# A change to a kernel

A Trainium2 kernel in Tile. Each change is traced through the code before it is run; then its result is given, and at the end why.

## The inputs

From the reference program:

~~~python
D_MODEL = 1024
BATCH = 1
SEQ = 256
DEPTH = 1
CHUNK = 64
N_META = 16
BLOCK = math.gcd(N_META, CHUNK)
N_MIXERS = 2
N_LAYERS_A = (DEPTH + N_MIXERS - 1) // N_MIXERS
N_LAYERS_B = DEPTH // N_MIXERS
EPS = 1e-6
D_FF = 2816
A_HEADS = 8
A_DK = D_MODEL // 2 // A_HEADS
A_DV = D_MODEL // A_HEADS
A_CONV = 4
A_QK = A_HEADS * A_DK
A_V = A_HEADS * A_DV
A_COLS = 2 * A_QK + 2 * A_V + 2 * A_HEADS
B_HEADS = 8
B_DK = 128
B_DV = D_MODEL // B_HEADS
B_F = B_HEADS * B_DK
B_I = B_HEADS * B_DV
B_COLS = 2 * B_F + 2 * B_I
DEPTH_2 = 2
N_A_LAYERS = DEPTH_2 // 2
N_B_LAYERS = DEPTH_2 - N_A_LAYERS
NEG_INF = -1e30
GDN_QK_HEADS = 8
GDN_V_HEADS = 16
GDN_HEAD_DIM = 128
GDN_QK_DIM = GDN_QK_HEADS * GDN_HEAD_DIM
GDN_V_DIM = GDN_V_HEADS * GDN_HEAD_DIM
GDN_CONV_DIM = 2 * GDN_QK_DIM + GDN_V_DIM
GDN_IN_DIM = GDN_CONV_DIM + GDN_V_DIM + 2 * GDN_V_HEADS
GDN_CONV_WIDTH = 4
GDN_CHUNK = 64
SWA_Q_HEADS = 16
SWA_KV_HEADS = 4
SWA_GROUP = SWA_Q_HEADS // SWA_KV_HEADS
SWA_WINDOW = 128
def setup_inputs(seed=0):
    out = dict(first_inputs(seed))
    for name, value in second_inputs(seed + 1).items():
        if name != "x":
            out[name + "_2"] = value
    return out
def setup_inputs(seed=0):
    import zlib
    import numpy as np
    out = dict(_drawn_inputs(seed))
    spreads = {}
    factors = {'a_conv_b': 3.451,
     'a_norm_w_2': 4.205,
     'a_out_norm_w_2': 6.774,
     'kv_norm_w_2': 8.0,
     'b_norm_w_2': 8.0,
     'b_sinks_2': 197.091,
     'ffn_norm_w_2': 4.184,
     'ffn_conv_b_2': 4.063,
     'final_norm_w_2': 22.533,
     'rel_bias_table_2': 3.201}
    for name, (base, spread) in spreads.items():
        noise = np.random.default_rng([zlib.crc32(name.encode()), seed]).standard_normal(out[name].shape)
        drawn = base * np.exp(spread * noise) if base else spread * noise
        out[name] = jnp.asarray(drawn.astype(out[name].dtype))
    for name, factor in factors.items():
        out[name] = (out[name] * factor).astype(out[name].dtype)
    return out
~~~

## The kernel

This version passes the check below. Parts that the changes do not touch are left out, as marked.

~~~python
import math
from contextlib import ExitStack, contextmanager
import numpy as np
import concourse.bass as bass
import concourse.tile as tile
from concourse import mybir
from concourse._compat import with_exitstack
F32 = mybir.dt.float32
F32R = mybir.dt.float32r
I32 = mybir.dt.int32
AF = mybir.ActivationFunctionType
ALU = mybir.AluOpType
AX = mybir.AxisListType
PSUM = bass.MemoryType.PSUM
DRAM = bass.MemoryType.DRAM
D = 1024
KD = 8
NM = 16
SEQ = 256
TT = NM + SEQ
KF = 22
EPS = 1e-6
NEG = -1e30
G_COL = 0
AC_W = 96
AC_B = AC_W + 32
GC_W = AC_B + 8
FC_W = GC_W + 128
FC_B = FC_W + 2 * 132
# ... lines 30 to 38 stand in the diff
NKC = 512
class Weave:
    def __init__(self, pe, dve):
        self.pe, self.fill_dve = pe, dve
        self.now = self.dve = self.block = self.pool = 0.0
        self.done, self.fillers, self.chains, self.active, self.delayed = set(), [], [], [], []
        self.free = [0.0] * 8
    def mark(self, *name):
        self.done.add(name)
    def work(self, d, after=0.0):
        self.dve = max(self.dve, self.now + after) + d
        return self.dve
    def later(self, gen, t):
        self.delayed.append([t, gen])
    def gate(self, depth):
        while self.now < self.free[-depth]:
            yield self.free[-depth]
    def step(self):
        while self.fillers:
            try:
                r = next(self.fillers[0])
            except StopIteration:
                self.fillers.pop(0)
                return True
            self.block = 1e9
            if r is None:
                self.now += self.pe
                self.work(self.fill_dve)
                return True
            if isinstance(r, float):
# ... lines 69 to 72 left out
    def advance(self, c, pool):
        try:
            cost, lat, d = next(c[1])
            self.now += cost
            c[0] = (self.work(d) if d else self.now) + lat
        except StopIteration:
            pool.remove(c)
    def need(self, name):
        while name not in self.done:
            ready = [c for c in self.delayed if c[0] <= self.now]
            if ready:
                self.advance(ready[0], self.delayed)
            elif not self.step():
                self.now = min([c[0] for c in self.delayed] + [self.block])
    def run(self, conc):
        while self.chains or self.active or self.delayed or self.fillers:
            for c in list(self.chains):
                if len(self.active) < conc and all(d in self.done for d in c[0]):
                    self.active.append([self.now, c[1]])
                    self.chains.remove(c)
            pick = None
            for pool in (self.delayed, self.active):
                for c in pool:
                    if pick is None and c[0] <= self.now:
                        pick = (c, pool)
            if pick is not None:
                self.advance(*pick)
            elif not self.step():
                self.now = min([c[0] for c in self.delayed + self.active] + [self.block])
@with_exitstack
def stack_kernel(ctx, tc, w, xt, cols, rows, gw, baw, rel, kc, kb, out):
    nc = tc.nc
    V, S, P_, T_ = nc.vector, nc.scalar, nc.gpsimd, nc.tensor
    const = ctx.enter_context(tc.tile_pool(name="const", bufs=1))
    wraw = ctx.enter_context(tc.tile_pool(name="wraw", bufs=4))
    wspl = ctx.enter_context(tc.tile_pool(name="wspl", bufs=5))
    act_p = ctx.enter_context(tc.tile_pool(name="act", bufs=1))
    wk = ctx.enter_context(tc.tile_pool(name="wk", bufs=2))
    sm = ctx.enter_context(tc.tile_pool(name="sm", bufs=2))
    pp = ctx.enter_context(tc.tile_pool(name="pp", bufs=1, space=PSUM))
    rot = [0]
    def ps_mm(tag=None):
        if tag is None:
            rot[0] += 1
            tag = "st" if rot[0] % 3 == 0 else "mm"
        return pp.tile([128, 512], F32, name=tag, tag=tag, bufs=2 if tag == "st" else 4)
    def ps_ax():
        return pp.tile([128, 512], F32, name="ax", tag="ax", bufs=2)
    def after(first, then):
# ... lines 122 to 127 stand in the diff
    whole = {}
    def in_extra(u):
        return state["extra"] is not None and u < state["end"] and u % 8 in (1, 4, 7)
    def load_half(u, raw=None):
        if raw is None:
            raw = whole.get(u)
            if raw is None:
                raw = wraw.tile([128, 1024], F32, name="raw", tag="raw")
            lastw[0] = nc.sync.dma_start(out=raw, in_=w[u // 2, :, (u % 2) * 1024:(u % 2) * 1024 + 1024])
        if u in whole:
            state["half"][u] = (raw, None, None)
            return
        pool = state["extra"] if in_extra(u) else wspl
        hi = pool.tile([128, 1024], F32R, name="whi", tag="whi")
        lo = pool.tile([128, 1024], F32R, name="wlo", tag="wlo")
        for c in ((0, 512), (512, 1024)):
            S.copy(hi[:, c[0]:c[1]], raw[:, c[0]:c[1]])
        for c in ((0, 512), (512, 1024)) if u == 0 else ((0, 1024),):
            V.tensor_tensor(out=lo[:, c[0]:c[1]], in0=raw[:, c[0]:c[1]], in1=hi[:, c[0]:c[1]].bitcast(F32),
                            op=ALU.subtract)
        state["half"][u] = (hi, lo, pool)
    @contextmanager
    def more_weights(first, tiles):
        with tc.tile_pool(name="wx", bufs=3) as pool:
            state["extra"], state["end"] = pool, (first + tiles) // 8
            yield
            state["extra"] = None
    def ahead(cur, want):
        while state["next"] < NH and state["next"] <= want:
            u = state["next"]
            extra = in_extra(u)
            live = [v for v in range(cur, u) if state["half"][v][2] is (state["extra"] if extra else wspl)]
# ... lines 160 to 163 left out
    def wtile(base, i):
        t = base + i
        hf = t // 8
        u = hf
# ... lines 168 to 171 left out
        ahead(hf, u)
        hi, lo, _ = state["half"][hf]
        c = (t % 8) * 128
        return hi[:, c:c + 128], None if lo is None else lo[:, c:c + 128]
# ... lines 176 to 188 left out
    for u in range(1, 4):
        raws.append(wraw.tile([128, 1024], F32, name="raw", tag="raw"))
# ... lines 191 to 211 left out
    def mm3(ps, wt, x, first, last):
        hi, lo = wt
        xhh, xll = x
        T_.matmul(ps, hi, xhh, start=first, stop=False)
        T_.matmul(ps, hi, xll, start=False, stop=False)
        lastmm[0] = T_.matmul(ps, lo, xhh, start=False, stop=last)
# ... lines 218 to 222 left out
    def proj(base, nm, kt, rhs, T, evac, group=0, mid=None, pss=None):
        m = 0
        if group:
# ... lines 226 to 235 left out
            if mid is not None:
# ... lines 237 to 255 left out
    def warm(ps, n, dep=None):
        for _ in range(n):
            ins = T_.matmul(ps[:, 0:128], ones, ones, start=True, stop=True)
            if dep is not None:
                after(dep, ins)
    class Norm:
# ... lines 262 to 266 left out
        def add(self, src, warm=True):
            a = self.acc[:, :self.T]
            if self.pe is not None:
# ... lines 270 to 277 left out
            else:
# ... lines 279 to 282 left out
                else:
                    self.last = sq
# ... lines 285 to 288 left out
        def finish(self, half=False, act=True, fill=(0, 0)):
# ... lines 290 to 296 left out
            if pa is None:
                pa = ps_ax()
                for src in (self.acc, self.last):
                    for i, o in enumerate(offs):
                        ins = T_.matmul(pa[:, i:i + 1], src[:, o:o + 128], ones[:, 0:1],
                                        start=src is self.acc and i == 0, stop=src is self.last and i == n - 1)
                if fill[0]:
                    warm(pw, fill[0], ins)
# ... lines 305 to 314 left out
            for i, o in enumerate(offs):
                wd = NM if (T == TT and i == 0) else 128
                ins = T_.transpose(pb[:, o:o + wd], rt[:wd, i:i + 1].to_broadcast([wd, 128]), ident[:wd, :wd])
            if fill[1]:
                warm(pw, fill[1], ins)
# ... lines 320 to 344 left out
    def down(base, kt, rhs, T, t0, post, fin, group=0, pss=None):
        if post is None:
# ... lines 347 to 365 left out
    def ffn(base, T, t0, rb, conv, post, fin, group=4, gi=None):
        with tc.tile_pool(name="hid", bufs=1) as hp, more_weights(base, 66 * KD):
# ... lines 368 to 370 left out
            def evac(m, ps):
# ... lines 372 to 375 left out
                if conv is None:
# ... lines 377 to 397 left out
            proj(base, 2 * KF, KD, xrhs(t0), T, evac, group=group, mid=None if gi is None else lambda: rescale(gi, t0, rb))
# ... lines 399 to 411 left out
    nc.gpsimd.dma_start(out=rowt, in_=bass.AP(tensor=rows.tensor, offset=rows.offset, ap=[[0, 128], [1, 64]]))
# ... lines 413 to 425 left out
    def lnsig(x, n, pool, dep=None):
# ... lines 427 to 429 left out
        ins = S.activation(out=e, in_=a, func=AF.Exp, scale=-1.0)
        if dep is not None:
            after(dep, ins)
# ... lines 433 to 448 left out
    with tc.tile_pool(name="ml", bufs=1) as mp, tc.tile_pool(name="mw", bufs=2) as mq, more_weights(base, 32 * KD):
# ... lines 450 to 545 left out
        def exp_after(ins):
            after(lastsilu[0], ins)
# ... lines 548 to 617 left out
            if i % 2 == 0:
                ogp(4 + i // 2)
                if i < 6:
                    sc(i // 2 + 1)
            if i:
                fin_head(i - 1)
        fin_head(7)
        base += 24 * KD
        down(base, 8, lambda k: (hh[:, k, :], hl[:, k, :]), SEQ, NM, (3, False), fin, group=4)
        base += 8 * KD
    _, rb = n2.finish()
    gdr = ctx.enter_context(tc.tile_pool(name="gdr", bufs=1, space=DRAM))
    UG = 4 * 129 * 32
    ud = [gdr.tile([16, UG], F32, name=f"ud{i}") for i in range(2)]
    xyd = [gdr.tile([64, 32, 64], F32, name=f"xyd{i}") for i in range(2)]
    n3 = []
    gv = ctx.enter_context(ExitStack())
    gvp = gv.enter_context(tc.tile_pool(name="gv", bufs=1))
    gx_ = gvp.tile([128, 4096], F32, name="gx", tag="Vn")
    xg = gx_[:, 0:2048].rearrange("p (k t) -> p k t", k=KD)
    u0 = base // 8 + 66
    whole.update({u0: gx_[:, 2048:3072], u0 + 1: gx_[:, 3072:4096], u0 + 2: None, u0 + 3: None})
    def fin(m):
        S.activation(out=xg[:, m, :], in_=h[:, m, NM:], func=AF.Identity, scale=gcol(6, m))
        if m == 0:
            n3.append(Norm(SEQ, True))
        n3[0].add(h[:, m, NM:])
    ffn(base, SEQ, NM, rb, None, (5, True), fin)
    base += 66 * KD
    _, rb = n3[0].finish()
    n4 = Norm(SEQ)
    with tc.tile_pool(name="gd", bufs=1) as gp, tc.tile_pool(name="gw", bufs=2) as gq:
        def unit():
            return gp.tile([128, SEQ], F32, name="u1k", tag="u1k", bufs=55)
        def unit_r():
            return gp.tile([128, SEQ], F32R, name="u1k", tag="u1k", bufs=55)
        Vn = gvp.tile([128, 2, 16, 128], F32, name="Vn", tag="Vn")
        bat = unit()
        nc.gpsimd.dma_start(out=bat, in_=baw.rearrange("p a b -> p (a b)"))
        pss = ps_mm("mm")
        qT, kT = {}, {}
        def conv4(c, ps, scaled=True):
            if not scaled:
                zr = wk.tile([128, TT], F32, name="zr", tag="sq", bufs=3)[:, :SEQ]
                V.tensor_tensor(out=zr, in0=ps, in1=rb[:, :SEQ], op=ALU.mult)
                ps = zr
            wc = lambda tap: colt[:, GC_W + tap * 32 + c:GC_W + tap * 32 + c + 1]
            y = wk.tile([128, TT], F32, name="gy", tag="fu0", bufs=3)[:, :SEQ]
            S.activation(out=y, in_=ps, func=AF.Copy, scale=wc(3))
            for d in (1, 2, 3):
                V.scalar_tensor_tensor(out=y[:, d:], in0=ps[:, :SEQ - d], scalar=wc(3 - d), in1=y[:, d:],
# ... lines 669 to 675 stand in the diff
                return ps_mm()
            nfill[0] += 1
            return ps_mm("st") if nfill[0] % 3 else ps_ax()
        tanh0 = [None]
        def tanh_silu(dst, y):
            t = wk.tile([128, TT], F32, name="vs", tag="fu1", bufs=2)[:, :SEQ]
            tanh0[0] = S.activation(out=t, in_=y, func=AF.Tanh, scale=0.5)
            V.scalar_tensor_tensor(out=dst, in0=t, scalar=1.0, in1=y, op0=ALU.add, op1=ALU.mult)
        def ev_qk(m, ps):
            y = conv4((m + 8) % 16, ps, m >= 4)
# ... lines 686 to 694 stand in the diff
            yield 0.0, 1.0, 0.0
            for i in range(2):
                T_.matmul(pss[:, i * 16 + m:i * 16 + m + 1], sq[:, i * 128:i * 128 + 128], ones[:, 0:1],
                          start=True, stop=True)
            fill.mark("q", m)
            yield 0.43, 0.0, 0.0
        def qkp(m):
            late = ("g",) in fill.done
            yield from fill.gate(3)
            ps = ps_fill(late)[:, :SEQ]
            b0 = base + pos["kq"[m // 8], m % 8] * KD
            for k in range(KD):
                mm3(ps, wtile(b0, k), xrhs(NM)(k), k == 0, k == KD - 1)
                yield
            ev_qk(m, ps)
        def vp(m):
            late = ("g",) in fill.done
            yield from fill.gate(3)
            ps = ps_fill(late)[:, :SEQ]
            b0 = base + pos["v", m] * KD
            for k in range(KD):
                mm3(ps, wtile(b0, k), xrhs(NM)(k), k == 0, k == KD - 1)
# ... lines 717 to 725 stand in the diff
            pt = ps_ax()
            for i in range(2):
                T_.transpose(pt[:, i * 128:i * 128 + 128], y[:, i * 128:i * 128 + 128], ident)
            for i in range(2):
                S.activation(out=Vn[:, i, m, :], in_=pt[:, i * 128:i * 128 + 128], func=AF.Copy,
                             scale=nkh[:, i, m // 2:m // 2 + 1])
            fill.mark("v", m)
            yield 0.43, 0.0, 0.0
        bar = gp.tile([32, SEQ], F32, name="bar")
        bab = gp.tile([128, 2, 32], F32, name="bab")
        def first():
            pss4 = [ps_mm()[:, :SEQ] for _ in range(4)]
            for k in range(KD):
                for j in range(4):
                    t = 4 * k + j
                    T_.matmul(pss4[j], wtile(base, t)[0], xg[:, k, :], start=k == 0, stop=k == KD - 1)
            psb = ps_ax()
            for k in range(KD):
                T_.matmul(psb[:32, :SEQ], bat[:, 32 * k:32 * k + 32], xg[:, k, :], start=k == 0, stop=k == KD - 1)
            V.tensor_tensor(out=bar, in0=psb[:32, :SEQ], in1=rb[:32, :SEQ], op=ALU.mult)
            rescale(6, NM, rb)
            for j in range(4):
                ev_qk(j, pss4[j])
        def gates():
            yield 0.0, 0.8, 0.0
            pbt = ps_ax()
            for i in range(2):
                T_.transpose(pbt[:, i * 32:i * 32 + 32], bar[:, i * 128:i * 128 + 128], ident[:32, :32])
            V.tensor_copy(bab, pbt[:, 0:64].rearrange("p (a b) -> p a b", a=2))
            yield 0.2, 0.3, 0.2
            fill.mark("b")
        ssk = gp.tile([128, 2, 8], F32, name="ssk")
        nq2 = gp.tile([128, 2, 8], F32, name="nq2")
        nk = gp.tile([128, 2, 8], F32, name="nk")
        nkh = gp.tile([128, 2, 8], F32, name="nkh")
        rk2 = gp.tile([128, 2, 8], F32, name="rk2")
        ax_ = gp.tile([128, 2, 16], F32, name="ax_")
        ea = gp.tile([128, 16], F32, name="ea")
        gg = gp.tile([128, 2, 16], F32, name="gg")
        bt = gp.tile([128, 2, 16], F32, name="bt")
        cc = gp.tile([128, 2, 16], F32, name="cc")
        cn = gp.tile([128, 2, 16], F32, name="cn")
        gc = gp.tile([128, 2, 16], F32, name="gc")
        gx = gp.tile([128, 16], F32, name="gx")
        def norms():
            psv = pss[:, 0:32].rearrange("p (a b) -> p a b", a=2)
            V.tensor_scalar(out=ssk, in0=psv[:, :, 0:8], scalar1=4.0 * EPS, scalar2=None, op0=ALU.add)
            sskf = ssk.rearrange("p a b -> p (a b)")
            rk = rsqrt_dve(sskf, 16, gp)
            V.tensor_tensor(out=nk.rearrange("p a b -> p (a b)"), in0=sskf, in1=rk, op=ALU.mult)
            V.tensor_scalar(out=nkh, in0=nk, scalar1=0.5, scalar2=None, op0=ALU.mult)
            V.reciprocal(rk2.rearrange("p a b -> p (a b)"), sskf)
            fill.mark("n")
            yield 0.0, 0.0, 2.4
        def norms_q():
            psv = pss[:, 0:32].rearrange("p (a b) -> p a b", a=2)
            V.tensor_scalar(out=nq2, in0=psv[:, :, 8:16], scalar1=4.0 * EPS, scalar2=4.0 * 128.0 * EPS,
                            op0=ALU.add, op1=ALU.mult)
            yield 0.0, 0.0, 0.1
            fill.mark("nq")
        def gates2():
            V.tensor_tensor(out=ax_, in0=bab[:, :, 16:32],
                            in1=rowt[:, 16:32].unsqueeze(1).to_broadcast([128, 2, 16]), op=ALU.add)
            axf = ax_.rearrange("p a b -> p (a b)")
            lg = lnsig(axf, 32, gp)
            V.tensor_scalar(out=axf, in0=axf, scalar1=0.0, scalar2=None, op0=ALU.max)
            V.scalar_tensor_tensor(out=axf, in0=lg, scalar=2.0, in1=axf, op0=ALU.mult, op1=ALU.add)
            after(tanh0[0], S.activation(out=ea, in_=rowt[:, 32:48], func=AF.Exp))
            V.scalar_tensor_tensor(out=gg, in0=ax_, scalar=-1.0, in1=ea.unsqueeze(1).to_broadcast([128, 2, 16]),
                                   op0=ALU.mult, op1=ALU.mult)
            S.activation(out=bt, in_=bab[:, :, 0:16], func=AF.Exp, scale=-1.0)
            btf = bt.rearrange("p a b -> p (a b)")
            V.tensor_scalar(out=btf, in0=btf, scalar1=1.0, scalar2=None, op0=ALU.add)
            V.reciprocal(btf, btf)
            for i in range(2):
                V.tensor_tensor(out=cc[:, i, :].rearrange("p (a b) -> p a b", b=2),
# ... lines 802 to 808 stand in the diff
            T_.matmul(pgc[:, 32:48], ones, gg[:, 0, :], start=True, stop=True)
            V.tensor_copy(gc, pgc[:, 0:32].rearrange("p (a b) -> p a b", a=2))
            V.tensor_tensor(out=gx, in0=pgc[:, 32:48], in1=gc[:, 0, :], op=ALU.subtract)
            yield 0.3, 0.3, 0.2
            fill.mark("g")
        N21, A, zs, hhs, hls = {}, {}, {}, {}, {}
        def urows(g):
            t = ud[g // 16]
            return bass.AP(tensor=t.tensor, offset=t.offset + (g % 16) * UG, ap=[[128, 128], [UG, 2], [1, 128]])
        def zp(m):
            yield from fill.gate(3)
            ps = ps_fill(True)[:, :SEQ]
            b0 = base + pos["z", m] * KD
            for k in range(KD):
                mm3(ps, wtile(b0, k), xrhs(NM)(k), k == 0, k == KD - 1)
                yield
            t = wk.tile([128, TT], F32, name="zt", tag="fu1", bufs=2)[:, :SEQ]
            S.activation(out=t, in_=ps, func=AF.Tanh, scale=0.5)
# ... lines 827 to 833 stand in the diff
            pk = ps_mm("mm")
            T_.matmul(pk[:, 0:256], kt[:, 0:128], kt, start=True, stop=True)
            T_.matmul(pk[:, 256:384], kt[:, 128:256], kt[:, 128:256], start=True, stop=True)
            pq = ps_mm("mm")
            T_.matmul(pq[:, 0:256], kt[:, 0:128], qt, start=True, stop=True)
            T_.matmul(pq[:, 256:384], kt[:, 128:256], qt[:, 128:256], start=True, stop=True)
            pqm = gq.tile([128, 2, 128], F32, name="pqm", tag="pqm", bufs=1)
            V.tensor_tensor(out=pqm, in0=pq[:, 0:384].rearrange("p (a b) -> p a b", a=3)[:, 0:3:2, :],
                            in1=tri.unsqueeze(1).to_broadcast([128, 2, 128]), op=ALU.mult)
            U, A[q8], N21[q8] = [unit(), unit()], [unit(), unit(), unit()], unit()
            pgs = ps_mm("mm")
            for j in range(2):
                vh = 2 * q8 + j
                pg = pgs[:, j * 256:j * 256 + 256]
                for i in range(2):
                    T_.transpose(pg[:, i * 128:i * 128 + 128], gc[:, i, vh:vh + 1].to_broadcast([128, 128]), ident)
                dc = gq.tile([128, 384], F32, name="dc", tag="dc", bufs=2)
                for i in range(2):
                    S.activation(out=dc[:, i * 256:i * 256 + 128], in_=pg[:, i * 128:i * 128 + 128], func=AF.Relu,
                                 scale=-1.0, bias=gc[:, i, vh:vh + 1])
                S.activation(out=dc[:, 128:256], in_=pg[:, 128:256], func=AF.Exp, bias=gx[:, vh:vh + 1])
                dv = dc.rearrange("p (a b) -> p a b", a=3)[:, 0:3:2, :]
                S.activation(out=dv, in_=dv, func=AF.Exp, scale=-1.0)
                for i in range(2):
                    V.scalar_tensor_tensor(out=U[j][:, i * 128:i * 128 + 128], in0=pk[:, i * 256:i * 256 + 128],
                                           scalar=cn[:, i, vh:vh + 1], in1=dc[:, i * 256:i * 256 + 128],
                                           op0=ALU.mult, op1=ALU.mult)
                t = fill.work(0.8)
                fill.later(ustore(q8, j, U[j]), t + 0.5)
                V.tensor_tensor(out=N21[q8][:, j * 128:j * 128 + 128], in0=pk[:, 128:256], in1=dc[:, 128:256],
                                op=ALU.mult)
# ... lines 865 to 878 stand in the diff
                while ("q", 8 + q8) not in fill.done:
                    yield 0.0, 0.5, 0.0
                yield from stage1(q8)
            fill.mark("f", hf)
        B = gp.tile([128, 32, 32], F32, name="B", tag="B")
        Z = gp.tile([128, 32, 32, 2], F32, name="Z", tag="Z")
        P_.memset(Z, 0.0)
        P_.memset(Z.rearrange("p a b t -> p (a b t)")[:, 0:2048:66], 1.0)
        tmp = gp.tile([128, 256], F32, name="tmp")
        lastinv = [None]
# ... lines 889 to 900 stand in the diff
                t = tmp[pr, 0:n * (i + 1)].rearrange("p (r j) -> p r j", r=n)
                ins = P_.tensor_tensor(out=t, in0=X[:, i, 0:i + 1].unsqueeze(1).to_broadcast([64, n, i + 1]),
                                 in1=B[pr, i, i + 1:32].unsqueeze(2).to_broadcast([64, n, i + 1]), op=ALU.mult)
                if first is None and lastinv[0] is not None:
                    after(lastinv[0], ins)
                first = ins
# ... lines 907 to 914 stand in the diff
            u = [unit(), unit()]
            for j in range(2):
                nc.sync.dma_start(out=u[j], in_=urows(4 * q8 + 2 * j))
            t = max(fill.now, turn[0])
            turn[0] = t + 5.0
            yield 0.0, t - fill.now, 0.0
            if q8 < 6:
                XY = xyt[q8 % 3]
            elif q8 == 6:
                XY = gp.tile([128, 4, 256], F32, name="XY", tag="B")
                P_.memset(XY, 0.0)
            else:
                XY = gp.tile([128, 2048], F32, name="XY", tag="Z")[:, 0:1024].rearrange("p (g c) -> p g c", g=4)
# ... lines 928 to 937 stand in the diff
            def us(g, r0, nr, c0, ncl):
                return u[g // 2][r0:r0 + nr, (g % 2) * 128 + c0:(g % 2) * 128 + c0 + ncl]
            r32 = unit()[:, 0:128].rearrange("p (g n) -> p g n", g=4)
            pr = ps_mm("mm")
            for b in (0, 64):
                for g in range(4):
                    ins = T_.matmul(pr[b + 32:b + 64, g * 32:g * 32 + 32], us(g, b, 32, b + 32, 32), X[b:b + 32, g, b:b + 32],
                                    start=True, stop=True)
                    if b == 0 and g == 0:
                        after(lastmm[0], ins)
            for b in (32, 96):
                S.copy(r32[b:b + 32], pr[b:b + 32, 0:128].rearrange("p (g n) -> p g n", g=4))
            yield 0.5, 0.9, 0.0
            px = ps_mm("mm")
            for b in (0, 64):
                for g in range(4):
                    T_.matmul(px[b:b + 32, g * 32:g * 32 + 32], r32[b + 32:b + 64, g, :],
                              Y[b + 32:b + 64, g, b + 32:b + 64], start=True, stop=True)
                for g in range(4 if b == 0 else 0):
                    T_.matmul(px[b + 32:b + 64, g * 32:g * 32 + 32], Y[b + 32:b + 64, g, b + 32:b + 64],
                              r32[b + 32:b + 64, g, :], start=True, stop=True)
            for b in (0, 64):
# ... lines 960 to 966 stand in the diff
                T_.matmul(pr[64:128, g * 64:g * 64 + 64], us(g, 0, 64, 64, 64), X[0:64, g, 0:64], start=True, stop=True)
            S.copy(r64[64:128], pr[64:128, 0:256].rearrange("p (g n) -> p g n", g=4))
            yield 0.43, 0.7, 0.0
            px = ps_mm("mm")
# ... lines 971 to 977 stand in the diff
            pcs = [unit(), unit()]
            pc = [pcs[g // 2][:, (g % 2) * 128:(g % 2) * 128 + 128] for g in range(4)]
            fill.need(("v", 2 * q8))
            fill.need(("v", 2 * q8 + 1))
            pw = ps_mm("mm")
            for j in range(2):
                vh = 2 * q8 + j
                T_.matmul(pw[:, j * 128:j * 128 + 128], Y[:, 2 * j], Vn[:, 0, vh, :], start=True, stop=True)
                S.activation(out=pc[2 * j], in_=pw[:, j * 128:j * 128 + 128], func=AF.Copy,
                             scale=cc[:, 0, vh:vh + 1])
            yield 0.43, 1.0, 0.0
            pw2 = ps_mm("mm")
            for j in range(2):
                T_.matmul(pw2[:, j * 128:j * 128 + 128], n21[:, j * 128:j * 128 + 128], pc[2 * j],
# ... lines 992 to 998 stand in the diff
                T_.matmul(pw3[:, j * 128:j * 128 + 128], Y[:, 2 * j + 1], Vn[:, 1, vh, :], start=True, stop=True)
                S.activation(out=pc[2 * j + 1], in_=pw3[:, j * 128:j * 128 + 128], func=AF.Copy,
                             scale=cc[:, 1, vh:vh + 1])
            yield 0.43, 1.0, 0.0
            yield from outp(q8, pc)
        def outp(q8, pc):
            aa = A.pop(q8)
            po = ps_mm("mm")
            ss = sm.tile([128, 4], F32, name="ss", tag="ss")
            for j in range(2):
                o0 = j * 256
                T_.matmul(po[:, o0:o0 + 128], aa[j][:, 0:128], pc[2 * j], start=True, stop=True)
                T_.matmul(po[:, o0 + 128:o0 + 256], aa[2][:, j * 128:j * 128 + 128], pc[2 * j], start=True, stop=False)
                T_.matmul(po[:, o0 + 128:o0 + 256], aa[j][:, 128:256], pc[2 * j + 1],
                          start=False, stop=True)
            obs = [unit(), unit()]
            ob = [obs[g // 2][:, (g % 2) * 128:(g % 2) * 128 + 128] for g in range(4)]
            for g in range(4):
                S.activation(out=ob[g], in_=po[:, g * 128:g * 128 + 128], func=AF.Square,
                             accum_out=ss[:, g:g + 1])
            rv = sm.tile([128, 4], F32, name="rv", tag="rv")
            V.scalar_tensor_tensor(out=rv.rearrange("p (j i) -> p j i", j=2),
                                   in0=ss.rearrange("p (j i) -> p j i", j=2), scalar=4.0 / 128.0,
                                   in1=nq2[:, :, q8].unsqueeze(1).to_broadcast([128, 2, 2]),
                                   op0=ALU.mult, op1=ALU.add)
# ... lines 1024 to 1030 stand in the diff
            for j in range(2):
                vh = 2 * q8 + j
                fill.need(("z", vh))
                y = gq.tile([128, 256], F32, name="gyo", tag="gyo", bufs=1)
                V.scalar_tensor_tensor(out=y, in0=pt[:, j * 256:j * 256 + 256], scalar=colt[:, WO_C:WO_C + 1],
# ... lines 1036 to 1042 stand in the diff
            while any(("v", m) not in fill.done for m in range(16)):
                yield ("v",)
            acc = [ps_mm("st"), ps_mm("st"), ps_ax(), ps_ax()]
            pss = [acc[j // 2][:, (j % 2) * SEQ:(j % 2) * SEQ + SEQ] for j in range(KD)]
            for k in range(16):
                while ("h", k // 2) not in fill.done:
                    yield ("h", k // 2)
                for j in range(KD):
                    mm3(pss[j], wtile(base_o, KD * k + j), (hhs[k], hls[k]), k == 0 and j % 2 == 0, k == 15 and j % 2 == 1)
                    yield
            for j in range(KD):
                ev_o(j, pss[j])
        def ev_o(m, ps):
# ... lines 1056 to 1061 stand in the diff
        fill.chains = [([("q", 4)], gates()), ([("q", m) for m in range(8)], norms()),
                       ([("q", m) for m in range(8, 16)], norms_q()), ([("n",), ("b",)], gates2()),
                       ([("g",)], front(0)), ([("s", 0)], invert(0)), ([("f", 0)], front(1)),
                       ([("s", 1), ("s", 0)], invert(1))]
        for q8 in range(8):
            cond = [("i", q8 // 4)]
            if 3 <= q8 < 6:
# ... lines 1069 to 1074 stand in the diff
    n5 = Norm(SEQ)
    def fin(m):
        prep(m, 7, NM)
        n5.add(h[:, m, NM:])
    bctx = ctx.enter_context(ExitStack())
    bp = bctx.enter_context(tc.tile_pool(name="bias", bufs=1))
    relt = bp.tile([32, 16], F32, name="relt")
    kbt = bp.tile([33, 384], F32, name="kbt")
    msk = bp.tile([16, 384], F32, name="msk")
    bv = bp.tile([16, 384], F32, name="bv")
    Tb = bp.tile([128, 16, 256], F32, name="Tb")
    bvd = gdr.tile([16, 16, 384], F32, name="bvd")
    def bias_in():
        nc.gpsimd.dma_start(out=relt, in_=rel)
        nc.gpsimd.dma_start(out=kbt, in_=kb)
        nc.gpsimd.dma_start(out=msk, in_=bass.AP(tensor=kb.tensor, offset=kb.offset + 32 * 384, ap=[[0, 16], [1, 384]]))
    def bias_rows():
        pb = ps_ax()
        T_.matmul(pb[:16, 0:384], relt, kbt[:32, :], start=True, stop=True)
        V.tensor_tensor(out=bv, in0=pb[:16, 0:384], in1=msk, op=ALU.add)
        nc.gpsimd.dma_start(out=bvd.rearrange("q h x -> h q x"), in_=bv.unsqueeze(1).to_broadcast([16, 16, 384]))
    pace = bp.tile([128, 16], F32, name="pace")
    def bias_tile(a):
        P_.tensor_copy(pace[:, a:a + 1], newest[0].bitcast(F32))
        nc.gpsimd.dma_start(out=Tb[8 * a:8 * a + 8], in_=bass.AP(
            tensor=bvd.tensor, offset=bvd.offset + (a % 2) * 8 * (16 * 384 - 1) + 127 - 16 * (a // 2), ap=[[16 * 384 - 1, 8], [384, 16], [1, 256]]))
    background[:] = [bias_in, lambda: None, bias_rows, lambda: None]
    for a in range(16):
        background += [lambda a=a: bias_tile(a)]
    ffn(base, SEQ, NM, rb, 0, None, fin, gi=9)
# ... lines 1105 to 1110 left out
    with more_weights(base, 20 * KD), tc.tile_pool(name="at", bufs=1) as ap_, tc.tile_pool(name="aw", bufs=2) as aq:
        kk = ap_.tile([128, 2, SEQ], F32, name="kk")
        vt = ap_.tile([128, 2, 256], F32, name="vt")
        hh = ap_.tile([128, 8, SEQ], F32R, name="ahh")
        hl = ap_.tile([128, 8, SEQ], F32R, name="ahl")
        def ev_kv(m, ps):
            if m < 2:
                V.tensor_tensor(out=kk[:, m, :], in0=ps, in1=rb[:, :SEQ], op=ALU.mult)
            else:
# ... lines 1120 to 1124 left out
                for i in range(2):
                    S.activation(out=vt[:, i, (m - 2) * 128:(m - 2) * 128 + 128], in_=pt[:, i * 128:i * 128 + 128],
                                 func=AF.Copy, scale=rt[:, i:i + 1])
        proj(base, 4, KD, xrhs(NM), SEQ, ev_kv, group=4)
# ... lines 1129 to 1137 left out
        def hq_of(m, hf):
            return (m if m < 4 else m + 4) + 4 * hf
        def sco(m):
# ... lines 1141 to 1144 left out
            for c0, c1, i, n in ((0, 128, 0, 128), (128, 384, 1, 256)):
                for hf in range(2):
                    pr = slice(64 * hf, 64 * hf + 64)
                    T_.matmul(pq[hf][:, c0:c1], qt[pr, 128 * i:128 * i + 128], kk[pr, (h0 + 4 * hf) // 8, 0:n],
                              start=True, stop=True)
            for hf in range(2):
                hq, ps_ = h0 + 4 * hf, pq[hf]
# ... lines 1152 to 1156 left out
                V.reduce_max(out=mx[:, hf, 0:1], in_=s[:, 0:128], axis=AX.X)
                V.reduce_max(out=mx[:, hf, 1:2], in_=s[:, 128:384], axis=AX.X)
                ss.append(s)
# ... lines 1160 to 1162 left out
            for hf in range(2):
                hq = h0 + 4 * hf
                sk = rowt[:, 48 + hq:49 + hq]
                s = ss[hf]
                V.tensor_scalar(out=nm[:, hf, :], in0=mx[:, hf, :], scalar1=sk, scalar2=-1.0,
                                op0=ALU.max, op1=ALU.mult)
                S.activation(out=s[:, 0:128], in_=s[:, 0:128], func=AF.Exp, bias=nm[:, hf, 0:1],
                             accum_out=dn[:, hf, 0:1])
                S.activation(out=s[:, 128:384], in_=s[:, 128:384], func=AF.Exp, bias=nm[:, hf, 1:2],
                             accum_out=dn[:, hf, 1:2])
                S.activation(out=es[:, hf, :], in_=nm[:, hf, :], func=AF.Exp, bias=sk)
# ... lines 1174 to 1176 left out
        def pv(m):
            ss, dn = pts.pop(m)
            pTs = []
            for hf in range(2):
                pt = ps_ax()
                for i in range(3):
                    T_.transpose(pt[:, i * 128:i * 128 + 128], ss[hf][:, i * 128:i * 128 + 128], ident)
                pT = aq.tile([128, 384], F32, name="pT", tag="pT", bufs=3)
                S.copy(pT, pt[:, 0:384])
                pTs.append(pT)
            po = ps_mm("mm" if m >= 6 else None)
            for hf in range(2):
                kv = hq_of(m, hf) // 4
                v0 = vt[:, 0, kv * 64:kv * 64 + 64]
                v1 = vt[:, 1, kv * 64:kv * 64 + 64]
                pT = pTs[hf]
                o0 = hf * 64
# ... lines 1194 to 1249 left out
def layout(inputs):
# ... lines 1251 to 1263 left out
    parts += [_tiles(gi[:, :6144], [dict(k=8, q=0, v=16, z=32)[kind] + m for kind, m in GD_ORDER], 4),
# ... lines 1265 to 1304 left out
def kernel(**inputs):
# ... lines 1306 to 1310 left out
    for n, a in arrs.items():
        arrays[f"in_{n}"] = a
        args[n] = nc.dram_tensor(f"in_{n}", a.shape, mybir.dt.from_np(a.dtype), kind="ExternalInput").ap()
    out = nc.dram_tensor("out_t", (128, 8, SEQ), F32, kind="ExternalOutput").ap()
# ... lines 1315 to 1320 left out
~~~

## The check

Each version is built for the chip and then run in the instruction-level simulator with its race detector on. The run must end, and the outputs must be finite and agree with the reference within bounds. A version can fail by a data race, a semaphore race, a deadlock, NaN or inf, wrong values, a read of memory that it has not written, or a refusal by the build. The simulator fills memory that was never written with NaN and refuses most reads of bytes that still belong to an earlier tile. Tile gives a tile its slot at its first write; tiles of one tag take their slots in the order in which the code first writes them, while other ready work may be reordered; a deadlock over slots is found when the kernel is built.

## Change 1, to the kernel above

~~~diff
--- before.py
+++ after.py
@@ -30,9 +30,9 @@
 WO_C = FC_B + 88
 NCOL = WO_C + 1
 LOOK = 3
-INVERT_COST = 55.0
-GD_ORDER = [(kind, m) for kind, a, b in (("k", 0, 8), ("q", 0, 4), ("z", 0, 8), ("q", 4, 8), ("z", 8, 16), ("v", 0, 16))
-            for m in range(a, b)]
+INVERT_COST = 51.0
+GD_ORDER = [(kind, m) for kind, a, b in (("k", 0, 8), ("q", 0, 4), ("z", 0, 8), ("q", 4, 8)) for m in range(a, b)]
+GD_ORDER += [km for m in range(8) for km in (("v", m), ("z", 8 + m))] + [("v", m) for m in range(8, 16)]
 K_ID = 0
 K_TRI = 128
 K_ML = 256
@@ -122,6 +122,17 @@
         tc.add_manual_dep(then.ins, first.ins.name,
                           mybir.DependencyInfo(mybir.DependencyClass.NoSync, mybir.DependencyReason.DATA),
                           reason="order")
+    class InOrder:
+        last = None
+        def keep(self, ins):
+            if self.last is not None:
+                after(self.last, ins)
+            self.last = ins
+            return ins
+        def matmul(self, *a, **k):
+            return self.keep(nc.tensor.matmul(*a, **k))
+        def transpose(self, *a, **k):
+            return self.keep(nc.tensor.transpose(*a, **k))
     lastw, lastmm = [None], [None]
     state = {"next": 0, "half": {}, "extra": None, "end": 0}
     NH = 2 * w.shape[0]
@@ -669,7 +680,7 @@
                                        op0=ALU.mult, op1=ALU.add)
             return y
         pos = {km: i for i, km in enumerate(GD_ORDER)}
-        fill = Weave(pe=0.32, dve=0.14)
+        fill = Weave(pe=0.355, dve=0.155)
         nfill = [0]
         def ps_fill(late):
             if not late:
@@ -686,9 +697,9 @@
             dst = unit()
             (kT if m < 8 else qT)[m % 8] = dst
             tanh_silu(dst, y)
-            t = fill.work(1.2 if m >= 4 else 1.55)
+            t = fill.work(1.43 if m >= 4 else 1.85)
             fill.free.append(t)
-            fill.later(sumsq(m, dst), fill.work(0.34, t + 0.6 - fill.now) + 0.3)
+            fill.later(sumsq(m, dst), fill.work(0.47, t + 0.6 - fill.now) + 0.3)
         def sumsq(m, src):
             sq = wk.tile([128, TT], F32, name="sq", tag="sq", bufs=3)
             S.activation(out=sq[:, :SEQ], in_=src, func=AF.Square)
@@ -717,9 +728,9 @@
                 yield
             y = conv4(16 + m, ps)
             tanh_silu(y, y)
-            t = fill.work(1.2)
+            t = fill.work(1.43)
             fill.free.append(t)
-            fill.later(vt(m, y), fill.work(0.34, t + 0.6 - fill.now) + 0.3)
+            fill.later(vt(m, y), fill.work(0.47, t + 0.6 - fill.now) + 0.4)
         def vt(m, y):
             while ("n",) not in fill.done:
                 yield 0.0, 0.5, 0.0
@@ -802,7 +813,7 @@
                                 in0=bt[:, i, :].rearrange("p (a b) -> p a b", b=2),
                                 in1=rk2[:, i, :].unsqueeze(2).to_broadcast([128, 8, 2]), op=ALU.mult)
             V.tensor_scalar(out=cn, in0=cc, scalar1=-1.0, scalar2=None, op0=ALU.mult)
-            yield 0.0, 1.5, 3.6
+            yield 0.0, 1.5, 5.0
             pgc = ps_ax()
             for i in range(2):
                 T_.matmul(pgc[:, i * 16:i * 16 + 16], tri, gg[:, i, :], start=True, stop=True)
@@ -827,7 +838,7 @@
             z = unit()
             V.scalar_tensor_tensor(out=z, in0=t, scalar=1.0, in1=ps, op0=ALU.add, op1=ALU.mult)
             zs[m] = z
-            fill.free.append(fill.work(0.34, 0.7))
+            fill.free.append(fill.work(0.42, 0.7))
             fill.mark("z", m)
         def stage1(q8):
             kt, qt = kT.pop(q8), qT.pop(q8)
@@ -865,14 +876,20 @@
                 V.tensor_tensor(out=A[q8][2][:, j * 128:j * 128 + 128], in0=pq[:, 128:256], in1=dc[:, 128:256],
                                 op=ALU.mult)
                 V.tensor_tensor(out=A[q8][j].rearrange("p (a b) -> p a b", a=2), in0=pqm, in1=dv, op=ALU.mult)
-                fill.work(1.1)
+                fill.work(1.17)
                 yield 0.86, 0.3, 0.0
         stored = [0]
         def ustore(q8, j, u):
             (nc.gpsimd if q8 < 4 else nc.scalar).dma_start(out=urows(4 * q8 + 2 * j), in_=u)
             stored[0] += 1
+            if stored[0] % 4 == 0 and stored[0] <= 8:
+                bload(stored[0] // 4 - 1)
             if stored[0] % 8 == 0:
                 fill.mark("s", stored[0] // 8 - 1)
+                yield 0.0, 4.0, 0.0
+                if stored[0] == 16:
+                    bload(2)
+                    bload(3)
             yield 0.0, 0.0, 0.0
         def front(hf):
             for q8 in range(4 * hf, 4 * hf + 4):
@@ -889,12 +906,15 @@
         xyt = [gp.tile([128, 4, 256], F32, name=f"XY{i}") for i in range(3)]
         for t in xyt:
             P_.memset(t, 0.0)
+        def bload(q):
+            pr = slice(32 * q, 32 * q + 32)
+            (nc.gpsimd if q < 2 else nc.scalar).dma_start(out=B[pr], in_=bass.AP(
+                tensor=ud[q // 2].tensor, offset=ud[q // 2].offset + 32 * (q % 2) * 129 * 32,
+                ap=[[129 * 32, 32], [128, 32], [1, 32]]))
         def invert(hf):
             p0 = 64 * hf
             pr = slice(p0, p0 + 64)
             X, Y = Z[pr, :, :, 0], Z[pr, :, :, 1]
-            nc.gpsimd.dma_start(out=B[pr], in_=bass.AP(tensor=ud[hf].tensor, offset=ud[hf].offset,
-                                                     ap=[[129 * 32, 64], [128, 32], [1, 32]]))
             first = None
             for i in range(31):
                 n = 31 - i
@@ -907,8 +927,8 @@
                 P_.tensor_tensor(out=X[:, i + 1:32, 0:i + 1], in0=X[:, i + 1:32, 0:i + 1], in1=t, op=ALU.add)
             lastinv[0] = P_.tensor_copy(Y, X.rearrange("p i j -> p j i"))
             nc.gpsimd.dma_start(out=xyd[hf], in_=Z[pr].rearrange("p a b t -> p a (b t)"))
-            fill.pool = max(fill.pool, fill.now + 6.0) + INVERT_COST
-            yield 0.0, fill.pool + 6.0 - fill.now, 0.0
+            fill.pool = max(fill.pool + 3.0, fill.now + 8.0) + INVERT_COST
+            yield 0.0, fill.pool + 8.0 - fill.now, 0.0
             fill.mark("i", hf)
         turn = [0.0]
         def levels(q8):
@@ -928,10 +948,11 @@
                 P_.memset(XY, 0.0)
             src = xyd[q8 // 4]
             for a in range(4):
-                ins = nc.sync.dma_start(out=XY[32 * a:32 * a + 32, :, 64 * a:64 * a + 64], in_=bass.AP(
+                ins = nc.scalar.dma_start(out=XY[32 * a:32 * a + 32, :, 64 * a:64 * a + 64], in_=bass.AP(
                     tensor=src.tensor, offset=src.offset + (16 * (q8 % 4) + a) * 2048,
                     ap=[[64, 32], [4 * 2048, 4], [1, 64]]))
                 after(lastw[0], ins)
+                after(lastmm[0], ins)
             xyv = XY.rearrange("p g (c t) -> p g c t", t=2)
             X, Y = xyv[:, :, :, 0], xyv[:, :, :, 1]
             yield 0.0, 3.0, 0.0
@@ -960,7 +981,7 @@
                 V.tensor_copy(Y[b:b + 32, :, b + 32:b + 64], px[b:b + 32, 0:128].rearrange("p (g n) -> p g n", g=4))
                 if b == 0:
                     V.tensor_copy(X[32:64, :, 0:32], px[32:64, 0:128].rearrange("p (g n) -> p g n", g=4))
-            yield 1.0, 0.4, 0.8
+            yield 0.9, 0.5, 0.9
             r64 = unit().rearrange("p (g n) -> p g n", g=4)
             pr = ps_mm("mm")
             for g in range(4):
@@ -971,7 +992,7 @@
             for g in range(4):
                 T_.matmul(px[0:64, g * 64:g * 64 + 64], r64[64:128, g, :], Y[64:128, g, 64:128], start=True, stop=True)
             V.tensor_copy(Y[0:64, :, 64:128], px[0:64, 0:256].rearrange("p (g n) -> p g n", g=4))
-            yield 0.43, 0.4, 0.3
+            yield 0.43, 0.5, 0.42
             yield from solve(q8, Y)
         def solve(q8, Y):
             n21 = N21.pop(q8)
@@ -992,7 +1013,7 @@
                           start=True, stop=True)
             V.tensor_tensor(out=Vn[:, 1, 2 * q8:2 * q8 + 2, :], in0=Vn[:, 1, 2 * q8:2 * q8 + 2, :],
                             in1=pw2[:, 0:256].rearrange("p (a b) -> p a b", a=2), op=ALU.subtract)
-            yield 0.43, 0.4, 0.34
+            yield 0.47, 0.5, 0.42
             pw3 = ps_mm("mm")
             for j in range(2):
                 vh = 2 * q8 + j
@@ -1024,7 +1045,7 @@
             ro = rsqrt_dve(rv, 4, sm)
             for g in range(4):
                 S.activation(out=ob[g], in_=po[:, g * 128:g * 128 + 128], func=AF.Copy, scale=ro[:, g:g + 1])
-            yield 1.28, 2.7, 1.2
+            yield 1.34, 4.2, 2.6
             pt = ps_mm("mm")
             for g in range(4):
                 T_.transpose(pt[:, g * 128:g * 128 + 128], ob[g], ident)
@@ -1036,7 +1057,7 @@
                                        in1=zs.pop(vh), op0=ALU.mult, op1=ALU.mult)
                 hhs[vh], hls[vh] = unit_r(), unit_r()
                 split(hhs[vh], hls[vh], y)
-            yield 0.85, 0.8, 1.5
+            yield 0.45, 1.0, 1.8
             fill.mark("h", q8)
         base_o = base + 48 * KD
         def op_all():
@@ -1056,6 +1077,7 @@
             V.tensor_tensor(out=h[:, m, NM:], in0=ps, in1=h[:, m, NM:], op=ALU.add)
             prep(m, 9, NM)
             n4.add(h[:, m, NM:])
+        T_ = InOrder()
         first()
         gen = {"k": qkp, "q": lambda m: qkp(8 + m), "v": vp, "z": zp}
         fill.fillers = [gen[kind](m) for kind, m in GD_ORDER[4:]] + [op_all()]
@@ -1069,6 +1091,7 @@
                 cond.append(("h", q8 - 3))
             fill.chains.append((cond, levels(q8)))
         fill.run(6)
+        T_ = nc.tensor
         base += 64 * KD
     gv.close()
     _, rb = n4.finish()
~~~

### Trace

1. The hunks, in order.
 - `INVERT_COST` goes from 55 to 51. `GD_ORDER` now alternates v0..7 with z8..15 and then gives v8..15.
 - Class `InOrder` adds a NoSync edge between each two matmuls or transposes.
 - The `Weave` costs and the `fill.work` amounts change.
 - `ustore` now calls `bload` and gains `yield 0.0, 4.0, 0.0`. `bload(q)` loads `B[32q:32q+32]`. `invert` loses its load of `B[pr]`, and its pool time changes.
 - The `levels` loads move to the scalar queue, with an edge from `lastmm[0]`.
 - More yield costs change. `T_` is rebound around `first()` and `fill.run(6)`.

2. `GD_ORDER`. Has any (kind, m) been lost? The old list has 8 k, 8 q, 16 z and 16 v, which is 48. The new one has 8 + 4 + 8 + 4 = 24, then 16 alternating, then 8, which is 48. `pos` and the layout line `for kind, m in GD_ORDER` both read this list, and `base_o = base + 48 * KD` still fits. The first four entries are still k0..k3, as `first()` assumes with `t = 4 * k + j`.

3. `InOrder` scoping. `T_` is a local of `stack_kernel` and its rebinding is in that same function, so `mm3` and the generators see it through the closure. `keep` returns the instruction, so `lastmm[0]` still receives one. All edges follow code order, so they add no cycle among themselves.

4. Can strict PE order now deadlock over PSUM slots? In `stage1`, `pk`, `pq` and `pgs` take 3 of the 4 "mm" slots and live across the yield after j=0. `pss` holds the fourth until `norms_q`. A level that asked for an "mm" tile in that gap would come before the j=1 transposes in code, and would block them. The modelled times matter here.
 - Each filler is 8 x 0.355 = 2.84. By PE time alone, with `gate(3)` and the DVE clock left out, k4..q3 end near 23, and `g` comes near 25 at the earliest.
 - On that count `front(0)` ends near 36. The DVE work of about 2 per store puts the eighth store near 44.
 - z0..7 and q4..7 are done near 66, and `front(1)` near 75 to 80.
 - On that count `("i", 0)` is near 44 + 8 + 51 + 8 = 111.
 
 The levels start well after `stage1(7)`. Inside `levels`, the printed lines evacuate `pr`, `px` and `pw` before each yield. By this estimate the overlap is not met.

5. Units, 55 slots. At about 111 the live ones are A and N21 (8 x 4 = 32) and at most 16 z. Three levels hold 6 tiles `u`, because their DMAs come before the turn yield. That gives 54, and `r32` makes 55. `r64` is first written after `r32`'s last reader in code, so it can take that slot. Each finished level drops 6 (A, N21, z) and adds 4 (hh, hl). This is tight, with no excess shown.

6. `op_all` holds two "st" and two "ax" tiles. It waits while any `("v", m)` is missing, and `vt`, which uses "ax", marks v only after its tile's last reader. The levels use "mm", so this closes.

7. `bload` addresses. One store writes a pair of heads with two chunks into rows of size UG = 4 x 129 x 32 = 16512. Four stores cover 8 rows, 132096 elements. `bload(0)` walks 32 steps of 129 x 32 = 4128, which is 132096. The match is exact, and q=1 begins at that offset. `bload(2)` and `bload(3)` do the same on `ud[1]`. The DMAs read the tile `ud` after its stores in code, so Tile makes the waits.

8. Who writes `B[pr]` before `invert` reads it, now that its own DMA is gone? For hf=0:
 - At `stored[0]` = 4, `bload(0)` is traced.
 - At 8, `bload(1)` is traced, and only then `fill.mark("s", 0)`.
 - `invert(0)` waits for `("s", 0)`, so `B[0:64]` is written first in code.
 
 The first half is sound.

9. For hf=1:
 - At `stored[0]` = 12 and 16, the test `stored[0] <= 8` fails.
 - At 16, `fill.mark("s", 1)` runs, then `yield 0.0, 4.0, 0.0`. `bload(2)` and `bload(3)` stand after that yield.
 - Could the generator from the eighth store load them early? It resumes about 4 later with `stored[0]` below 16, since stores 9 to 16 need q12..q15, tens of units away. It skips the `if`.

10. Does anything hold `invert(1)` back for those 4 units? Its chain is `([("s", 1), ("s", 0)], invert(1))`. After the sixteenth `ustore` yields, `advance` sets its time to now + 4.0. The next pass of `run` looks at the chains. Both marks are present, and about two entries are active (`invert(0)` in its long wait, and perhaps the end of `front(1)`), fewer than 6. So `invert(1)` joins with time `self.now`. The pick takes any entry with `c[0] <= self.now`. `ustore` does not qualify, and `invert(1)` does, before any filler advances time.

11. The generator `invert(1)` has no yield before its loop. For i=0 it issues `P_.tensor_tensor(... in1=B[pr, i, i + 1:32] ...)` with pr = 64:128, then continues to i=30 (`n` = 1), stores `xyd[1]` and yields at last. All 31 trips read `B[64:128]`, and no write of those partitions stands before them in code. The tile does have a slot, from `bload(0)`, but that wrote only partitions 0 to 31, and `bload(1)` 32 to 63.

12. Could Tile order the later DMA before the reads? It derives dependencies from the traced order. Reads traced first make the later `bload(2)` a write after read, so the DMA waits for the reads. The bytes under `B[64:128]` are therefore unwritten by this tile: either never written at all, or left from tiles of earlier pools such as "hid" at released addresses. The simulator refuses the latter, and NaN would stand in the former. This holds on every schedule of the engines, since the code order is fixed by the Python run.

13. The `levels` loads on the scalar queue. The Trainium skill's page on DMA says SP and ACT both issue HWDGE, so a plain copy is legal there. Order with the `xyd` store comes from Tile's dependency. The edge from `lastmm[0]` points to an earlier matmul, so there is no cycle.

14. Weighing. Slot pressure under strict PE order is a possible fault that the estimates do not reach. The read of `B[64:128]` before `bload(2)` and `bload(3)` is certain, and comes at the first trip of `invert(1)`. The forecast is a read of memory that the tile never wrote, with NaN as the lesser alternative if the read itself is let through.

Verdict before the run: it reads memory that it has not written, or goes out of bounds (chance of passing: 8 in 100).

### Result

The version read memory that it had not written, or went out of bounds.

~~~text
RuntimeError: Attempt to read data for sbuf tensor B_6819 (id: 836) accessed memory that's potentially conflicting with
  - wlo_6423 (line 153, id: 768)
~~~

## Trying a fix

Steps 9 to 12 found it: the refused read of `B_6819` is the `B[64:128]` read in `invert(1)`, traced before `bload(2)` and `bload(3)`, and `wlo_6423` is the earlier owner of those bytes. The mark `("s", 1)` must follow both loads; moving it keeps the delayed loads and their queue.

~~~diff
--- before.py
+++ after.py
@@ -886,9 +886,9 @@
                 bload(stored[0] // 4 - 1)
             if stored[0] % 8 == 0:
-                fill.mark("s", stored[0] // 8 - 1)
-                yield 0.0, 4.0, 0.0
                 if stored[0] == 16:
+                    yield 0.0, 4.0, 0.0
                     bload(2)
                     bload(3)
+                fill.mark("s", stored[0] // 8 - 1)
             yield 0.0, 0.0, 0.0
         def front(hf):
~~~

`invert(1)` now waits for a mark set after `bload(2)` and `bload(3)`, so all 64 partitions it reads are written first in code. The eighth store still marks after `bload(1)`. `stored[0]` stays 16 across the yield, as no store follows. The new risk is a trace shifted by about 4 units, which could disturb the tight count of 55 units or the ordered PSUM slots; the failing version did get through its build with nearly the same order. Chance of passing: 83 in 100.

The patched version passed the check.

The pass confirms that the mark came too early. The patched version was not run on a chip. The patch cures the fault: both loads are now traced before `invert(1)` can start. It gives up only the early admission of `invert(1)` in the modelled gap, and the yield after the eighth store, which led to no load. The moved loads, their queue and the 4.0 delay remain. No printed line shows the slip elsewhere. The run tested the other hunks only together.

## Why change 1 failed

The task's check sets the rule: a read of memory that the version has not written can fail it, and most reads of bytes that still belong to an earlier tile are refused. Before the change `invert` traced its own load of `B[pr]` ahead of its loop, so `("s", 1)` had to vouch for the stores alone.

A chip would be harmed too (not run): the reads, traced first, make the loads wait for them, so the second inversion would work on leftover bytes.

The trace in hindsight. The forecast was right, and by the real cause; steps 8 to 11 decided it. One detail of step 7 is false: a store does not write a pair of heads. `U[j]` belongs to the one head `vh = 2 * q8 + j`, and `urows(4 * q8 + 2 * j)` puts its two chunks into two rows. The count of 8 rows for four stores still holds: 8 x 16512 = 132096 = 32 x 4128. Step 12 left open whose bytes lay there and offered "hid" as an example; they were a `wlo` tile's. The error is a refused read of tile data, so the build likely got through. The pass of the patched version settles the slot doubts of steps 4 and 5 for that version: its 55 unit slots sufficed, though the run does not show how many were in use at once. Those steps rested on modelled times and partly on left-out lines.

To carry over. When a load moves out of its consumer into a coroutine that also signals readiness, check that the load is traced before the mark that lets the consumer run. Tile orders accesses as traced, so a late write becomes a write after read.
